# A change to a kernel

A Trainium2 kernel in Tile for eight cores. Each change is traced through the code before it is run; then its result is given, and at the end why.

## The inputs

From the reference program:

~~~python
D_MODEL = 2048
BATCH = 1
SEQ = 256
DEPTH = 1
CHUNK = 64
D_BRANCH = D_MODEL // 2
HEAD_DIM = 64
RWKV_HEADS = D_BRANCH // HEAD_DIM
ATTN_HEADS = D_BRANCH // HEAD_DIM
LORA_DECAY = 64
LORA_ICLR = 64
DECAY_SCALE = 0.606531
PAST_CHUNKS = 8
PAST = PAST_CHUNKS * CHUNK
BAND = (PAST_CHUNKS + 1) * CHUNK
REL_CLIP = 256
N_BRANCH = 2
NORM_EPS = 1e-6
GN_EPS = 64e-5
IN_SIZES = (D_BRANCH,) * 8 + (D_MODEL,) * 2
D_IN = sum(IN_SIZES)
kernel_name = "hybrid_rwkv7_chunkattn_gated_block"
_first_inputs = setup_float32
_narrow_inputs = setup_float32
~~~

The reference program's inputs, by name, type and shape, before any split over the cores:

~~~text
x: bfloat16 [1, 256, 2048]
pre_norm_g: bfloat16 [1, 2048]
post_norm_g: bfloat16 [1, 2048]
w_in: bfloat16 [1, 2048, 12288]
mu_rkv: bfloat16 [1, 3, 1024]
mu_wa: bfloat16 [1, 2, 2048]
w0: bfloat16 [1, 1024]
w1: bfloat16 [1, 2048, 64]
w2: bfloat16 [1, 64, 1024]
a0: bfloat16 [1, 1024]
a1: bfloat16 [1, 2048, 64]
a2: bfloat16 [1, 64, 1024]
k_k: bfloat16 [1, 1024]
k_a: bfloat16 [1, 1024]
r_k: bfloat16 [1, 16, 64]
ln_x_g: bfloat16 [1, 1024]
ln_x_b: bfloat16 [1, 1024]
rel_bias: bfloat16 [1, 16, 513]
w_branch_rwkv: bfloat16 [1, 1024, 2048]
w_branch_attn: bfloat16 [1, 1024, 2048]
b_merge: bfloat16 [1, 2, 2048]
w_out: bfloat16 [1, 2048, 2048]
~~~

## The kernel

This version passes the check below. Lines that stand in the diff are not repeated here, as marked.

~~~python
from concourse import mybir
import concourse.bass as bass
BF = mybir.dt.bfloat16
F = mybir.dt.float32
A = mybir.AluOpType
AF = mybir.ActivationFunctionType
X = mybir.AxisListType.X
GROUPS = [list(range(8))]
DECAY = 0.606531
def input_shard_spec():
    a = ("core_a", "core_b", "hbm")
    return {
        "mu_rkv": (None, None, a),
        "w0": (None, a), "a0": (None, a), "k_k": (None, a), "k_a": (None, a),
        "ln_x_g": (None, a), "ln_x_b": (None, a),
        "w2": (None, None, a), "a2": (None, None, a),
        "r_k": (None, a, None), "rel_bias": (None, a, None),
        "w_branch_rwkv": (None, None, a), "w_branch_attn": (None, None, a),
        "b_merge": (None, None, a), "w_out": (None, None, a),
        "post_norm_g": (None, a),
# ... lines 21 to 27 stand in the diff
    out = outs[0]
    TAGS = {"w_r": "wr", "evr": "wr", "w_k": "wk", "eva": "wk",
            "w_mr": "wmr", "evm0": "wmr", "w_ma": "wma", "evm1": "wma", "w_qa": "wqa", "evo0": "wqa", "w_ka": "wka", "evo1": "wka"}
    def T(shape, dt, name):
        return sb.tile(shape, dt, name=name, tag=TAGS.get(name, name))
    BUFS = {"c": 2, "pj": 2, "at": 2, "inv": 2}
    def PS(tag, dt=F):
        return pp.tile([128, 512 if dt == F else 1024], dt, name=tag, tag=tag, bufs=BUFS[tag])
    def mm(o, l, r, start=True, stop=True, **k):
        PE.matmul(o, l, r, start=start, stop=stop, **k)
    gm = T([12, 512], BF, "gm")
    nc.scalar.dma_start(out=gm[0:4, :], in_=ins["pre_norm_g"][0].rearrange("(q c) -> q c", q=4))
    nc.scalar.dma_start(out=gm[4:12, :], in_=ins["mu_wa"][0].rearrange("b (q c) -> (b q) c", q=4))
    xv = ins["x"][0].rearrange("(t p) d -> p t d", p=128)
    xq = [T([128, 2, 512], BF, f"x{q}") for q in range(4)]
    w1a1 = T([128, 2, 16, 64], BF, "w1a1")
    def load_x(q):
        nc.sync.dma_start(out=xq[q][:], in_=xv[:, :, 512 * q:512 * q + 512])
    load_x(0)
    for b, n in enumerate(("w1", "a1")):
        nc.sync.dma_start(out=w1a1[:, b].rearrange("p (q i) c -> p q i c", q=4),
                          in_=ins[n][0].rearrange("(q p i) c -> p q i c", q=4, p=128))
    for q in (1, 2, 3):
        load_x(q)
    pid = nc.sync.partition_id()
    rows = T([32, 128], BF, "rows")
    w2a2 = T([128, 128], BF, "w2a2")
    tiny = [(w2a2[0:64, :], ins["w2"][0]), (w2a2[64:128, :], ins["a2"][0]), (rows[0:3, :], ins["mu_rkv"][0])]
    late = []
    for i, n in enumerate(["w0", "a0", "k_k", "k_a", "ln_x_g", "ln_x_b"]):
        (tiny if i < 2 else late).append((rows[3 + i:4 + i, :], ins[n][:, :]))
    late.append((rows[9:10, :], ins["r_k"].rearrange("o h n -> o (h n)")))
    late.append((rows[10:14, :], ins["b_merge"][0].rearrange("b (t p) -> (b t) p", p=128)))
    def load_tiny(n):
        for _ in range(n):
            o, i = tiny.pop(0)
            nc.sync.dma_start(out=o, in_=i)
    wv = ins["w_in"][0].rearrange("(q p i) c -> p q i c", q=4, p=128)
    wg = {}
    def load_w(name, j):
        wg[name] = T([128, 16, 128], BF, "w_" + name)
        for q in range(4):
            nc.sync.dma_start(out=wg[name][:, 4 * q:4 * q + 4], in_=wv[:, q, :, bass.ds(pid * 128 + j * 1024, 128)])
            if tiny:
                load_tiny(1)
    load_w("k", 1)
    load_w("v", 2)
    load_w("r", 0)
    load_w("qa", 4)
    load_w("ka", 5)
    wb = {}
    def load_m(n, j):
        wg[n] = T([128, 16, 256], BF, "w_" + n)
        for q in range(4):
            nc.sync.dma_start(out=wg[n][:, 4 * q:4 * q + 4], in_=wv[:, q, :, bass.ds(pid * 256 + 8192 + j * 2048, 256)])
    def load_b(n, key):
        wb[n] = T([128, 8, 256], BF, "wb_" + n)
        nc.sync.dma_start(out=wb[n][:], in_=ins[key][0].rearrange("(r p) c -> p r c", p=128))
    load_m("ma", 1)
    bw = T([128, 2, 384], BF, "bw")
    rb = ins["rel_bias"]
    for h in range(2):
        rbv = rb[0, h:h + 1, 1:2]
        nc.sync.dma_start(out=bw[:, h, :], in_=bass.AP(rbv.tensor, rbv.offset, [[1, 128], [1, 384]]))
    load_w("va", 6)
    load_w("zr", 3)
    load_w("za", 7)
    load_b("a", "w_branch_attn")
    load_m("mr", 0)
    load_b("r", "w_branch_rwkv")
    wo = T([128, 16, 256], BF, "wo")
    nc.sync.dma_start(out=wo[:], in_=ins["w_out"][0].rearrange("(k p) c -> p k c", p=128))
    gpb = T([128, 256], BF, "gpb")
    gpv = ins["post_norm_g"]
    nc.sync.dma_start(out=gpb[:], in_=gpv[0:1, :].to_broadcast([128, 256]))
    ones = T([128, 128], BF, "ones")
    ident = T([128, 128], BF, "ident")
    V.memset(ones[:], 1.0)
    P.affine_select(ident[:], ones[:], [[-1, 128]], A.is_equal, 0.0, base=0, channel_multiplier=1)
    for o, i in late:
        P.dma_start(out=o, in_=i)
    onesb = T([128, 512], BF, "onesb")
    V.memset(onesb[:], 1.0)
    onesf = T([128, 128], F, "onesf")
    V.memset(onesf[:], 1.0)
    identf = T([128, 128], F, "identf")
    V.tensor_copy(identf[:], ident[:])
    neghalf = T([128, 2], F, "neghalf")
    V.memset(neghalf[:], -0.5)
    bones = T([128, 128], BF, "bones")
    V.memset(bones[:], 0.0)
    V.memset(bones[0:64, 0:64], 1.0)
    V.memset(bones[64:128, 64:128], 1.0)
    hsel = T([128, 2], BF, "hsel")
    V.memset(hsel[:], 0.0)
    V.memset(hsel[0:64, 0:1], 1.0)
    V.memset(hsel[64:128, 1:2], 1.0)
    zeros = T([128, 128], BF, "zeros")
    V.memset(zeros[:], 0.0)
    cmat = T([128, 128], BF, "cmat")
    V.scalar_tensor_tensor(cmat[:], bones[:], -1.0 / 64, ident[:], A.mult, A.add)
    identc2 = T([128, 2, 64], BF, "identc2")
    for i in range(2):
# ... lines 131 to 136 stand in the diff
    hT = T([128, 16, 256], BF, "hT")
    g32 = T([128, 4, 4], F, "g32")
    muwa = T([128, 2, 4, 4], BF, "muwa")
    ssq = T([128, 2, 4], F, "ssq")
    junk = T([128, 512], BF, "junk")
    junka = T([128, 512], BF, "junka")
    wd = T([128, 2, 16, 64], BF, "wd")
    lba = T([128, 257], F, "lba")
    V.memset(lba[:, 0:1], 0.0)
    E = mybir.EngineType
    warm = T([128, 2], BF, "warm")
    S.activation(warm[:], ones[:, 0:2], AF.Tanh)
    with tc.manual_schedule(engines={E.PE, E.Activation, E.DVE}):
        wps = PS("pj")
        for _ in range(6):
            mm(wps[:, 0:512], ones[:], onesb[:])
        gps = PS("c", BF)
        gpv = gps[:, 0:48].rearrange("p (i n) -> p i n", i=4)
        for i in range(4):
            PE.transpose(gpv[:, i, :], gm[0:12, i::4], ident[0:12, 0:12])
        V.tensor_copy(g32[:], gpv[:, :, 0:4].rearrange("p i q -> p q i"))
        V.tensor_copy(muwa[:], gpv[:, :, 4:12].rearrange("p i (b q) -> p b q i", b=2))
        mu16 = muwa[:].rearrange("p b q i -> p b (q i)")
        def turn(q):
            tp = PS("c" if q % 2 else "at", BF)
            tpv = tp[:].rearrange("p (k t) -> p k t", k=4)
            for i in range(4):
                for j in range(2):
                    PE.transpose(tpv[:, i, 128 * j:128 * j + 128], xq[q][:, j, i::4], ident[:])
            na = 4 if q == 0 else 2
            for i in range(na):
                S.activation(hT[:, 4 * q + i, :], tpv[:, i, :], AF.Copy, scale=g32[:, q, i:i + 1])
            return tpv[:, na:4], na
        def turn_v(q, rest):
            tpv, na = rest
            V.tensor_tensor(hT[:, 4 * q + na:4 * q + 4, :], tpv,
                            g32[:, q, na:4].unsqueeze(2).to_broadcast([128, 4 - na, 256]), A.mult)
        def stat(e, q):
            for j in range(2):
                xs_ = xq[q][:, j, :]
                if e is S:
                    S.activation(junka[:], xs_, AF.Square, accum_out=ssq[:, j, q:q + 1])
                else:
                    V.scalar_tensor_tensor(junk[:], xs_, 1.0, xs_, A.mult, A.mult, accum_out=ssq[:, j, q:q + 1])
        lp1, lp0 = PS("inv"), PS("inv")
        def lora(l, w, q):
            for k in range(4 * q, 4 * q + 4):
                for b in range(2):
                    mm(l[64 * b:64 * b + 64, 0:256], w[:, b, k, :], hT[:, k, :], start=(k == 0), stop=(k == 15))
        def warm_up(n):
            for _ in range(n):
                mm(wps[:, 0:512], ones[:], onesb[:])
        turn(0)
        warm_up(2)
        V.tensor_tensor(wd[:, 0], w1a1[:, 0], mu16[:, 0].unsqueeze(2).to_broadcast([128, 16, 64]), A.mult)
        P.tensor_tensor(wd[:, 1], w1a1[:, 1], mu16[:, 1].unsqueeze(2).to_broadcast([128, 16, 64]), A.mult)
        r1 = turn(1)
        turn_v(1, r1)
        warm_up(1)
        lora(lp0, w1a1, 0)
        r2 = turn(2)
        turn_v(2, r2)
        lora(lp0, w1a1, 1)
        r3 = turn(3)
        turn_v(3, r3)
        for q in (2, 3):
            lora(lp0, w1a1, q)
        for q in range(4):
            lora(lp1, wd, q)
        for q in (0, 1):
            stat(V, q)
        for q in (2, 3):
            stat(S, q)
        vps = PS("at", BF)
        PE.transpose(vps[:, 0:14], rows[0:14, :], ident[0:14, 0:14])
        vec = T([128, 14], F, "vec")
        V.tensor_copy(vec[:], vps[:, 0:14])
        MU = lambda i: vec[:, i:i + 1]
        KK, KA, LG, LB = vec[:, 5:6], vec[:, 6:7], vec[:, 7:8], vec[:, 8:9]
        vec2 = T([128, 10], F, "vec2")
        V.tensor_scalar(vec2[:, 0:3], vec[:, 0:3], -1.0, 1.0, A.mult, A.add)
        V.tensor_scalar(vec2[:, 3:5], vec[:, 3:5], 0.5, None, A.mult)
        V.tensor_scalar(vec2[:, 5:6], KA, 0.5, None, A.mult)
        V.tensor_scalar(vec2[:, 6:7], KA, -0.5, 1.0, A.mult, A.add)
        bmh = T([128, 4], F, "bmh")
        V.tensor_scalar(bmh[:], vec[:, 10:14], 0.5, None, A.mult)
        rkones = T([128, 128], BF, "rkones")
        V.tensor_scalar(rkones[:], bones[:], vec[:, 9:10], None, A.mult)
        rstd = T([128, 2], F, "rstd")
        V.tensor_reduce(rstd[:], ssq[:], X, A.add)
        V.tensor_scalar(rstd[:], rstd[:], 1.0 / 2048, 1e-6, A.mult, A.add)
        P.tensor_tensor(rstd[:], rstd[:], neghalf[:], A.pow)
# ... lines 229 to 256 stand in the diff
    V.tensor_tensor(lt[:], lt[:], lba[:, 0:256], A.add)
    V.tensor_tensor(lt[:], lt[:], lba[:, 1:257], A.subtract)
# ... lines 259 to 264 stand in the diff
    tw = T([128, 256], F, "tw")
# ... lines 266 to 271 stand in the diff
    L5 = T([128, 4, 65], F, "L5")
    fl = lambda t: t.rearrange("p c t -> p (c t)")
    V.tensor_tensor_scan(fl(L5[:]), fl(rst[:]), fl(lw[:]), 0.0, A.mult, A.add)
    c4 = lambda t: t.rearrange("p (c t) -> p c t", t=64)
    eP, eI, eV = (T([128, 256], BF, n) for n in ("eP", "eI", "eV"))
# ... lines 277 to 319 stand in the diff
                    cs = slice(128 * j + 64 * f, 128 * j + 64 * f + 64)
# ... lines 321 to 349 stand in the diff
            for f in range(2):
                mm(ps[HF[f], 64 * h:64 * h + 64], TT1[HF[f], j, h, :], identc2[HF[f], 0, :])
        t1 = T([128, 2, 64], BF, f"T1_{j}")
        evac(j, t1[:], ps[:, 0:128].rearrange("p (h t) -> p h t", h=2))
# ... lines 354 to 368 stand in the diff
                for f in range(2):
                    mm(tps[HF[f], 128 + 64 * h:192 + 64 * h], xs[j][HF[f], h, :], TTc[j][HF[f], h, :])
            if not last:
                for h in range(2):
                    for f in range(2):
                        mm(tps[HF[f], 64 * h:64 * h + 64], TTc[j][HF[f], h, :], xs[j][HF[f], h, :])
            tt = T([128, 2, 2, 64], BF, f"TTn{b}_{j}")
            if last:
                evac(j, tt[:, 1], tps[:, 128:256].rearrange("p (h t) -> p h t", h=2))
# ... lines 378 to 479 stand in the diff
                o = yp[HF[f], HF[h]]
                mm(o, LrkT[HF[f], j, h, :], Vn[j][HF[f], HF[h]], start=False, stop=False)
                mm(o, LrbT[HF[f], j, h, :], H[j][HF[f], h, :], start=False, stop=(j == 0 and f == 0 and h == 1))
        for f in range(2):
# ... lines 484 to 517 stand in the diff
            bt_ = T([128, n], BF, f"bias{h}{j}")
            hi = 255 + 128 * j
# ... lines 520 to 559 stand in the diff
        mm(op_[hs, 0:256], va[:, 0, hs], PT[:, h, 0, :], stop=False)
        mm(op_[hs, 128:256], va[:, 1, hs], PT[:, h, 1, 128:256], start=False)
    ya = T([128, 256], BF, "ya")
# ... lines 563 to 606 stand in the diff
        ps = PS("at")
        for q in range(16):
            mm(ps[:, 0:256], evm[:, q // 2, q % 2, :], wo[:, q, :], start=(q == 0), stop=(q == 15))
        jk = T([128, 256], BF, f"jk{j}")
        sc = T([128, 1], F, f"sc{j}")
        S.activation(jk[:], ps[:, 0:256], AF.Square, scale=0.5, accum_out=sc[:])
        V.scalar_tensor_tensor(om[:, 0:256], ps[:, 0:256], 0.5, gpb[:], A.mult, A.mult)
        V.tensor_copy(om[:, 256:257], sc[:])
        V.tensor_tensor(om[:, 257:258], sc[:], om[:, 256:257], A.subtract)
        evo = T([128, 8, 258], BF, f"evo{j}")
        _bcast(tc, evo, om[:], "R p c -> S p R c", f"o{j}")
        tot = T([128, 1], F, f"tot{j}")
        V.tensor_reduce(tot[:], evo[:, :, 256:258], mybir.AxisListType.XY, A.add)
        V.tensor_scalar(tot[:], tot[:], 1.0 / 2048, 1e-6, A.mult, A.add)
        P.tensor_tensor(tot[:], tot[:], neghalf[:, 0:1], A.pow)
        for q in range(4):
            res = T([128, 2, 256], BF, f"res{j}{q}")
            if q % 2 == 0:
                V.tensor_scalar(res[:], evo[:, 2 * q:2 * q + 2, 0:256], tot[:], None, A.mult)
            else:
                S.activation(res[:], evo[:, 2 * q:2 * q + 2, 0:256], AF.Copy, scale=tot[:])
# ... lines 628 to 643 stand in the diff
        inc = cc.remote_dma_broadcast_einops(dst[:], src, remote_sem=s, repeat=pat)
        cc.wait_inc(s, inc, acquire=[dst[:]])
~~~

## The check

Each version is built for the chip and then run in the instruction-level simulator with its race detector on. The run must end, and the outputs must be finite and agree with the reference within bounds. A version can fail by a data race, a semaphore race, a deadlock, NaN or inf, wrong values, a read of memory that it has not written, or a refusal by the build. The simulator fills memory that was never written with NaN and refuses most reads of bytes that still belong to an earlier tile. Tile gives a tile its slot at its first write; tiles of one tag take their slots in the order in which the code first writes them, while other ready work may be reordered; a deadlock over slots is found when the kernel is built.

## Change 1, to the kernel above

~~~diff
--- before.py
+++ after.py
@@ -21,7 +21,8 @@
     }
 def kernel(tc, ins, outs):
     with tc.sbuf_pool(name="sb", bufs=1) as sb, tc.psum_pool(name="ps", bufs=1) as pp:
-        _body(tc, ins, outs, sb, pp)
+        with tc.manual_schedule(engines={mybir.EngineType.PE}):
+            _body(tc, ins, outs, sb, pp)
 def _body(tc, ins, outs, sb, pp):
     nc = tc.nc
     V, S, P, PE = nc.vector, nc.scalar, nc.gpsimd, nc.tensor
@@ -131,6 +132,28 @@
         V.tensor_tensor(identc2[:, i], ident[:, 0:64], ident[:, 64:128], A.add)
     lev = [1, 2, 4, 8, 16, 32]
     lm = {}
+    I32 = mybir.dt.int32
+    ti, si, xi = (T([128, 64], I32, n) for n in ("ti", "si", "xi"))
+    P.iota(ti[:], [[1, 64]], base=0, channel_multiplier=0)
+    P.iota(si[:], [[0, 64]], base=0, channel_multiplier=1)
+    V.tensor_scalar(si[:], si[:], 63, None, A.bitwise_and)
+    V.tensor_tensor(xi[:], ti[:], si[:], A.bitwise_xor)
+    tf, sf, xf = (T([128, 64], F, n) for n in ("tf", "sf", "xf"))
+    for o_, i_ in ((tf, ti), (sf, si), (xf, xi)):
+        V.tensor_copy(o_[:], i_[:])
+    mskT = T([128, 2, 64], BF, "mskT")
+    V.tensor_tensor(mskT[:, 0, :], tf[:], sf[:], A.is_gt)
+    V.tensor_tensor(mskT[:, 1, :], tf[:], sf[:], A.is_ge)
+    cb = {}
+    for b in lev:
+        cb[b] = T([128, 64], BF, f"cb{b}")
+        V.scalar_tensor_tensor(cb[b][:], xf[:], float(b), mskT[:, 0, :], A.is_ge, A.mult)
+    for b in lev:
+        if b == 32:
+            lm[b] = cb[b]
+        else:
+            lm[b] = T([128, 64], BF, f"lm{b}")
+            V.tensor_tensor(lm[b][:], cb[b][:], cb[2 * b][:], A.subtract)
     rst = T([128, 4, 65], F, "rst")
     V.memset(rst[:], 1.0)
     V.memset(rst[:, :, 0:1], 0.0)
@@ -229,28 +252,47 @@
         dg = T([128, 2, 128], F, "dg")
         for j in range(2):
             V.tensor_scalar(dg[:, j, :], identf[:], rstd[:, j:j + 1], None, A.mult)
+    rbc = T([128, 256], F, "rbc")
+    def rbc_matmul():
         rps = PS("c")
         mm(rps[:, 0:256], onesf[:], dg[:].rearrange("p a b -> p (a b)"))
-        rbc = T([128, 256], F, "rbc")
         S.activation(rbc[:], rps[:, 0:256], AF.Copy)
-    mskT = T([128, 2, 64], BF, "mskT")
-    for i, op in ((0, A.is_gt), (1, A.is_ge)):
-        mf = T([128, 128], BF, f"mf{i}")
-        P.affine_select(mf[:], bones[:], [[1, 128]], op, 0.0, base=0, channel_multiplier=-1)
-        P.tensor_tensor(mskT[:, i, :], mf[:, 0:64], mf[:, 64:128], A.add)
-    for b in lev:
-        m = T([128, 128], BF, f"lmf{b}")
-        nb = 64 // b
-        P.memset(m[:], 0.0)
-        P.memset(m[:].rearrange("p (n h b) -> p n h b", h=2, b=b)[:, :, 1, :], 1.0)
-        m3 = m[:].rearrange("p (n c) -> p n c", c=2 * b)
-        P.affine_select(m3, m3, [[-2 * b, nb], [0, 2 * b]], A.is_ge, 0.0, base=0, channel_multiplier=1)
-        P.affine_select(m3, m3, [[2 * b, nb], [0, 2 * b]], A.is_ge, 0.0, base=b - 1, channel_multiplier=-1)
-        lm[b] = T([128, 64], BF, f"lm{b}")
-        P.tensor_tensor(lm[b][:], m[:, 0:64], m[:, 64:128], A.add)
-    def proj(ps_ap, w, c0=0):
-        for k in range(16):
-            mm(ps_ap, w[:, k, c0:c0 + 128], hT[:, k, :], start=(k == 0), stop=(k == 15))
+    queue = []
+    def fill(n):
+        while n > 0 and queue:
+            try:
+                n -= next(queue[0])
+            except StopIteration:
+                queue.pop(0)
+    def drain():
+        fill(1 << 20)
+    def gproj(w, done, c0=0):
+        ps = PS("pj")
+        for k_ in range(16):
+            mm(ps[:, 0:256], w[:, k_, c0:c0 + 128], hT[:, k_, :], start=(k_ == 0), stop=(k_ == 15))
+            if k_ < 15:
+                yield 1
+        done(ps)
+        yield 1
+    raws, shf = {}, {}
+    for n in "kvr":
+        raws[n] = T([128, 257], F, "raw_" + n)
+        V.memset(raws[n][:, 0:1], 0.0)
+    def shifted(n):
+        idx = "rkv".index(n)
+        def done(ps):
+            raw = raws[n]
+            V.tensor_tensor(raw[:, 1:257], ps[:, 0:256], rbc[:], A.mult)
+            tmp = T([128, 256], F, "tmp_" + n)
+            S.activation(tmp[:], raw[:, 1:257], AF.Copy, scale=vec2[:, idx:idx + 1])
+            shf[n] = T([128, 256], BF, "t_" + n)
+            V.scalar_tensor_tensor(shf[n][:], raw[:, 0:256], MU(idx), tmp[:], A.mult, A.add)
+        return gproj(wg[n], done)
+    queue += [shifted("k")]
+    fill(15)
+    rbc_matmul()
+    drain()
+    k = shf["k"]
     lt = T([128, 256], F, "lt")
     V.tensor_tensor(lba[:, 1:257], lp1[:, 0:256], rbc[:], A.mult)
     V.tensor_tensor(lt[:], lp0[:, 0:256], rbc[:], A.mult)
@@ -259,6 +301,13 @@
     lsb = T([128, 256], BF, "lsb")
     S.activation(lsb[0:64, :], lt[0:64, :], AF.Tanh)
     S.activation(lsb[64:128, :], lt[64:128, :], AF.Copy)
+    sq = T([128, 256], BF, "sq")
+    S.activation(sq[:], k[:], AF.Square, scale=KK)
+    kkr, kf, k2, bb = (T([128, 256], BF, n) for n in ("kkr", "kf", "k2", "bb"))
+    V.tensor_scalar(kkr[:], k[:], KK, None, A.mult)
+    queue += [shifted("v")]
+    drain()
+    v = shf["v"]
     l2 = PS("c"), PS("c")
     mm(l2[0][:, 0:256], w2a2[0:64, :], lsb[0:64, :])
     mm(l2[1][:, 0:256], w2a2[64:128, :], lsb[64:128, :])
@@ -266,6 +315,12 @@
     ta = T([128, 256], BF, "ta")
     S.activation(tw[:], l2[0][:, 0:256], AF.Tanh, scale=0.5, bias=vec2[:, 3:4])
     S.activation(ta[:], l2[1][:, 0:256], AF.Tanh, scale=0.5, bias=vec2[:, 4:5])
+    sps = PS("at")
+    for j in range(2):
+        mm(sps[:, 2 * j:2 * j + 2], sq[:, 128 * j:128 * j + 128], hsel[:])
+    nn = T([128, 4], F, "nn")
+    V.tensor_scalar(nn[:], sps[:, 0:4], 1e-24, -2.0, A.max, A.mult)
+    V.reciprocal(nn[:], nn[:])
     lw = T([128, 4, 65], F, "lw")
     V.memset(lw[:, :, 0:1], 0.0)
     V.tensor_scalar(lw[:, :, 1:65], tw[:].rearrange("p (c t) -> p c t", t=64), -DECAY / 2, -DECAY / 2, A.mult, A.add)
@@ -277,43 +332,55 @@
     PC = T([128, 4], F, "PC")
     S.activation(c4(eI[:]), L5[:, :, 1:65], AF.Exp, scale=-1.0)
     S.activation(c4(eV[:]), L5[:, :, 0:64], AF.Exp)
-    S.activation(PC[:], L5[:, :, 64], AF.Exp)
-    S.activation(c4(eP[:]), L5[:, :, 1:65], AF.Exp)
-    def shifted(n):
-        idx = "rkv".index(n)
-        ps = PS("pj")
-        proj(ps[:, 0:256], wg[n])
-        raw = T([128, 257], F, "raw_" + n)
-        V.memset(raw[:, 0:1], 0.0)
-        V.tensor_tensor(raw[:, 1:257], ps[:, 0:256], rbc[:], A.mult)
-        tmp = T([128, 256], F, "tmp_" + n)
-        S.activation(tmp[:], raw[:, 1:257], AF.Copy, scale=vec2[:, idx:idx + 1])
-        t = T([128, 256], BF, "t_" + n)
-        V.scalar_tensor_tensor(t[:], raw[:, 0:256], MU(idx), tmp[:], A.mult, A.add)
-        return t
-    k = shifted("k")
-    sq = T([128, 256], BF, "sq")
-    S.activation(sq[:], k[:], AF.Square, scale=KK)
-    sps = PS("c")
-    for j in range(2):
-        mm(sps[:, 2 * j:2 * j + 2], sq[:, 128 * j:128 * j + 128], hsel[:])
-    nn = T([128, 4], F, "nn")
-    V.tensor_scalar(nn[:], sps[:, 0:4], 1e-24, -2.0, A.max, A.mult)
-    V.reciprocal(nn[:], nn[:])
-    kkr, kf, k2, bb = (T([128, 256], BF, n) for n in ("kkr", "kf", "k2", "bb"))
-    V.tensor_scalar(kkr[:], k[:], KK, None, A.mult)
     V.tensor_scalar(kf[:], ta[:], vec2[:, 5:6], vec2[:, 6:7], A.mult, A.add)
     V.scalar_tensor_tensor(bb[:], ta[:], 1.0, kkr[:], A.add, A.mult)
     AR = T([128, 2, 256], BF, "AR")
     bt, kt, be, ke, rk = (T([128, 256], BF, n) for n in ("bt", "kt", "be", "ke", "rk"))
+    V.tensor_tensor(bt[:], bb[:], eI[:], A.mult)
     V.tensor_tensor(AR[:, 0, :], kkr[:], eV[:], A.mult)
-    V.tensor_tensor(bt[:], bb[:], eI[:], A.mult)
+    queue += [shifted("r")]
+    drain()
+    r = shf["r"]
+    qT, kT = T([128, 256], BF, "qT"), T([128, 256], BF, "kT")
+    va = T([128, 2, 128], BF, "va")
+    def done_q(ps):
+        V.scalar_tensor_tensor(qT[:], ps[:, 0:256], 0.125, rbc[:], A.mult, A.mult)
+    def done_k(ps):
+        V.tensor_tensor(kT[:], ps[:, 0:256], rbc[:], A.mult)
+    def gva():
+        for j in range(2):
+            ps = PS("pj")
+            for kb in range(16):
+                mm(ps[:, 0:128], hT[:, kb, 128 * j:128 * j + 128], wg["va"][:, kb, :], start=(kb == 0), stop=(kb == 15))
+                if kb < 15:
+                    yield 0.5
+            S.activation(va[:, j, :], ps[:, 0:128], AF.Copy, scale=rstd[:, j:j + 1])
+            yield 0.5
+    sil = {}
+    def gsilu(n):
+        def done(ps):
+            zs = T([128, 256], F, "zs_" + n)
+            V.tensor_tensor(zs[:], ps[:, 0:256], rbc[:], A.mult)
+            th = T([128, 256], F, "th_" + n)
+            S.activation(th[:], zs[:], AF.Tanh, scale=0.5)
+            sil[n] = T([128, 256], F, "sl_" + n)
+            V.scalar_tensor_tensor(sil[n][:], th[:], 1.0, zs[:], A.add, A.mult)
+        return gproj(wg[n], done)
+    tg = {n: T([128, 2, 256], F, "tg" + n) for n in ("ma", "mr")}
+    def ggate(n, ct):
+        bi = 0 if n == "mr" else 1
+        def done(ps):
+            g = T([128, 256], F, f"g{n}{ct}")
+            V.tensor_tensor(g[:], ps[:, 0:256], rbc[:], A.mult)
+            S.activation(tg[n][:, ct], g[:], AF.Tanh, scale=0.5, bias=bmh[:, 2 * bi + ct:2 * bi + ct + 1])
+        return gproj(wg[n], done, 128 * ct)
+    queue += [gproj(wg["qa"], done_q), gproj(wg["ka"], done_k), ggate("ma", 0), ggate("ma", 1), gva(), gsilu("zr"), gsilu("za"),
+              ggate("mr", 0)]
     HF = [slice(0, 64), slice(64, 128)]
-    LabT = T([128, 2, 2, 64], BF, "LabT")
-    def prod(l, i):
+    def prod(l, i, tag="c"):
         pvs = []
         for h in range(2):
-            ps = PS("c")
+            ps = PS(tag)
             pv = ps[:, 0:128].rearrange("p (j t) -> p j t", j=2)
             for j in range(2):
                 for f in range(2):
@@ -321,29 +388,94 @@
                     mm(pv[HF[f], j, :], l[HF[h], cs], AR[HF[h], i, cs])
             pvs.append(pv)
         return pvs
+    def evac(j, o, i):
+        if j:
+            S.activation(o, i, AF.Copy)
+        else:
+            V.tensor_copy(o, i)
     pvs = prod(bt, 0)
+    LabT = T([128, 2, 2, 64], BF, "LabT")
     for j in range(2):
         for h in range(2):
             n1 = nn[:, 2 * j + h:2 * j + h + 1]
-            if h == 0:
+            if j:
                 S.activation(LabT[:, j, h, :], pvs[h][:, j, :], AF.Copy, scale=n1)
             else:
                 V.tensor_scalar(LabT[:, j, h, :], pvs[h][:, j, :], n1, None, A.mult)
     LT = {}
     lab4 = LabT[:].rearrange("p j h t -> p (j h) t")
+    TT1 = T([128, 2, 2, 64], BF, "TT1")
     for b in lev:
         LT[b] = T([128, 2, 2, 64], BF, f"LT{b}")
-        e = V if b in (1, 2, 4) else P
-        e.tensor_tensor(LT[b][:].rearrange("p j h t -> p (j h) t"), lab4, lm[b][:].unsqueeze(1).to_broadcast([128, 4, 64]), A.mult)
-    TT1 = T([128, 2, 2, 64], BF, "TT1")
-    V.tensor_tensor(TT1[:].rearrange("p j h t -> p j (h t)"), LT[1][:].rearrange("p j h t -> p j (h t)"),
-                    identc2[:].rearrange("p h t -> p (h t)").unsqueeze(1).to_broadcast([128, 2, 128]), A.add)
+        V.tensor_tensor(LT[b][:].rearrange("p j h t -> p (j h) t"), lab4, lm[b][:].unsqueeze(1).to_broadcast([128, 4, 64]), A.mult)
+        if b == 1:
+            V.tensor_tensor(TT1[:].rearrange("p j h t -> p j (h t)"), LT[1][:].rearrange("p j h t -> p j (h t)"),
+                            identc2[:].rearrange("p h t -> p (h t)").unsqueeze(1).to_broadcast([128, 2, 128]), A.add)
+    S.activation(PC[:], L5[:, :, 64], AF.Exp)
+    S.activation(c4(eP[:]), L5[:, :, 1:65], AF.Exp)
+    V.tensor_tensor(k2[:], k[:], kf[:], A.mult)
+    V.tensor_tensor(kt[:], k2[:], eI[:], A.mult)
+    V.tensor_tensor(AR[:, 1, :], r[:], eP[:], A.mult)
+    pcb = PC[:].unsqueeze(2).to_broadcast([128, 4, 64])
+    P.tensor_tensor(c4(be[:]), c4(bt[:]), pcb, A.mult)
+    P.tensor_tensor(c4(ke[:]), c4(kt[:]), pcb, A.mult)
+    dps = {}
+    for c in (1, 2):
+        dps[c] = T([128, 128], BF, f"dp{c}")
+        P.tensor_scalar(dps[c][:], ident[:], PC[:, c:c + 1], None, A.mult)
+    P.tensor_tensor(rk[:], r[:], k2[:], A.mult)
+    Wm, Bn, Kn, Vn = {}, {}, {}, {}
+    LakT, LrbT, LrkT = (T([128, 2, 2, 64], BF, n) for n in ("LakT", "LrbT", "LrkT"))
+    ms = lambda i: mskT[:, i, :].unsqueeze(1).to_broadcast([128, 2, 64])
+    def side_lak():
+        pvs = prod(kt, 0)
+        for h in range(2):
+            V.tensor_tensor(LakT[:, :, h, :], pvs[h], ms(0), A.mult)
+    def side_nat(j):
+        js = slice(128 * j, 128 * j + 128)
+        tp = PS("c")
+        mm(tp[:, 0:128], v[:, js], cmat[:])
+        mm(tp[:, 128:256], AR[:, 0, js], ident[:])
+        mm(tp[:, 256:384], ke[:, js], ident[:])
+        mm(tp[:, 384:512], be[:, js], ident[:])
+        W = T([128, 2, 128], BF, f"W{j}")
+        kv = T([128, 2, 128], BF, f"kvn{j}")
+        S.activation(kv[:, 1, :], tp[:, 0:128], AF.Copy)
+        S.activation(W[:, :, 0:64], tp[:, 128:256].rearrange("p (h d) -> p h d", h=2), AF.Copy)
+        V.tensor_copy(kv[:, 0, :], tp[:, 256:384])
+        bn = T([128, 2, 64], BF, f"bn{j}")
+        for h in range(2):
+            V.tensor_scalar(bn[:, h, :], tp[:, 384 + 64 * h:448 + 64 * h], nn[:, 2 * j + h:2 * j + h + 1], None, A.mult)
+        Kn[j], Vn[j] = kv[:, 0, :], kv[:, 1, :]
+        Bn[j] = bn[:].rearrange("p h d -> p (h d)")
+        Wm[j] = W
+    def side_lv():
+        for j in range(2):
+            lv = PS("c")
+            for h in range(2):
+                for f in range(2):
+                    mm(lv[HF[f], 64 * h:64 * h + 64], LakT[HF[f], j, h, :], Vn[j][HF[f], HF[h]])
+            evac(j, Wm[j][:, :, 64:128], lv[:, 0:128].rearrange("p (h d) -> p h d", h=2))
+    def side_lrb():
+        pvs = prod(bt, 1)
+        for j in range(2):
+            for h in range(2):
+                V.scalar_tensor_tensor(LrbT[:, j, h, :], pvs[h][:, j, :], nn[:, 2 * j + h:2 * j + h + 1], mskT[:, 1, :], A.mult, A.mult)
+    def side_lrk():
+        pvs = prod(kt, 1)
+        for h in range(2):
+            V.tensor_tensor(LrkT[:, :, h, :], pvs[h], ms(1), A.mult)
+    bv = T([128, 256], F, "bv")
+    def side_bonus():
+        bps = PS("at")
+        mm(bps[:, 0:256], rkones[:], rk[:])
+        V.tensor_tensor(bv[:], bps[:, 0:256], v[:], A.mult)
+    sides = [side_lak, lambda: side_nat(0), lambda: side_nat(1), side_lv, side_lrb, side_lrk, side_bonus]
+    def side():
+        if sides:
+            sides.pop(0)()
+    fill(7)
     Tc, TTc = {}, {}
-    def evac(j, o, i):
-        if j:
-            S.activation(o, i, AF.Copy)
-        else:
-            V.tensor_copy(o, i)
     for j in range(2):
         ps = PS("inv")
         for h in range(2):
@@ -354,15 +486,20 @@
         Tc[j], TTc[j] = t1[:], TT1[:, j]
     for b in lev[1:]:
         last = b == lev[-1]
-        xs = {}
+        xs, xp = {}, {}
         for j in range(2):
-            xps = PS("inv")
-            mm(xps[:, 0:128], ident[:], identc2[:].rearrange("p h t -> p (h t)"), stop=False)
+            xp[j] = PS("inv")
+            mm(xp[j][:, 0:128], ident[:], identc2[:].rearrange("p h t -> p (h t)"), stop=False)
+        fill(2)
+        for j in range(2):
             for h in range(2):
                 for f in range(2):
-                    mm(xps[HF[f], 64 * h:64 * h + 64], LT[b][HF[f], j, h, :], Tc[j][HF[f], h, :], start=False, stop=(h == 1))
+                    mm(xp[j][HF[f], 64 * h:64 * h + 64], LT[b][HF[f], j, h, :], Tc[j][HF[f], h, :], start=False, stop=(h == 1))
             xs[j] = T([128, 2, 64], BF, f"X{b}_{j}")
-            evac(j, xs[j][:], xps[:, 0:128].rearrange("p (h t) -> p h t", h=2))
+            evac(j, xs[j][:], xp[j][:, 0:128].rearrange("p (h t) -> p h t", h=2))
+        fill(3)
+        if b > 2:
+            side()
         for j in range(2):
             tps = PS("inv")
             for h in range(2):
@@ -378,102 +515,69 @@
             else:
                 evac(j, tt[:], tps[:, 0:256].rearrange("p (a h t) -> p a h t", a=2, h=2))
             Tc[j], TTc[j] = tt[:, 0], tt[:, 1]
-    v = shifted("v")
-    V.tensor_tensor(k2[:], k[:], kf[:], A.mult)
-    V.tensor_tensor(kt[:], k2[:], eI[:], A.mult)
-    pcb = PC[:].unsqueeze(2).to_broadcast([128, 4, 64])
-    P.tensor_tensor(c4(be[:]), c4(bt[:]), pcb, A.mult)
-    P.tensor_tensor(c4(ke[:]), c4(kt[:]), pcb, A.mult)
-    r = shifted("r")
-    V.tensor_tensor(AR[:, 1, :], r[:], eP[:], A.mult)
-    P.tensor_tensor(rk[:], r[:], k2[:], A.mult)
-    Wm, Bn, Kn, Vn = {}, {}, {}, {}
-    LakT = T([128, 2, 2, 64], BF, "LakT")
-    LrbT = T([128, 2, 2, 64], BF, "LrbT")
-    LrkT = T([128, 2, 2, 64], BF, "LrkT")
-    ms = lambda i: mskT[:, i, :].unsqueeze(1).to_broadcast([128, 2, 64])
-    pvs = prod(kt, 0)
-    for h in range(2):
-        V.tensor_tensor(LakT[:, :, h, :], pvs[h], ms(0), A.mult)
-    for j in range(2):
-        js = slice(128 * j, 128 * j + 128)
-        tp = PS("c")
-        mm(tp[:, 0:128], AR[:, 0, js], ident[:])
-        mm(tp[:, 128:256], be[:, js], ident[:])
-        mm(tp[:, 256:384], ke[:, js], ident[:])
-        mm(tp[:, 384:512], v[:, js], cmat[:])
-        W = T([128, 2, 128], BF, f"W{j}")
-        kv = T([128, 2, 128], BF, f"kvn{j}")
-        S.activation(kv[:], tp[:, 256:512].rearrange("p (a b) -> p a b", a=2), AF.Copy)
-        S.activation(W[:, :, 0:64], tp[:, 0:128].rearrange("p (h d) -> p h d", h=2), AF.Copy)
-        bn = T([128, 2, 64], BF, f"bn{j}")
-        for h in range(2):
-            S.activation(bn[:, h, :], tp[:, 128 + 64 * h:192 + 64 * h], AF.Copy, scale=nn[:, 2 * j + h:2 * j + h + 1])
-        Kn[j], Vn[j] = kv[:, 0, :], kv[:, 1, :]
-        Bn[j] = bn[:].rearrange("p h d -> p (h d)")
-        Wm[j] = W
-        lv = PS("c")
-        for h in range(2):
-            for f in range(2):
-                mm(lv[HF[f], 64 * h:64 * h + 64], LakT[HF[f], j, h, :], Vn[j][HF[f], HF[h]])
-        V.tensor_copy(W[:, :, 64:128], lv[:, 0:128].rearrange("p (h d) -> p h d", h=2))
-    pvs = prod(bt, 1)
-    for j in range(2):
-        for h in range(2):
-            V.scalar_tensor_tensor(LrbT[:, j, h, :], pvs[h][:, j, :], nn[:, 2 * j + h:2 * j + h + 1], mskT[:, 1, :], A.mult, A.mult)
-    pvs = prod(kt, 1)
-    for h in range(2):
-        V.tensor_tensor(LrkT[:, :, h, :], pvs[h], ms(1), A.mult)
+        fill(1)
+        if b > 2:
+            side()
+    fill(3)
     G, H, ZT = {}, {}, {}
     flat = lambda t: t.rearrange("p h d -> p (h d)")
-    dps = {}
-    for c in (1, 2):
-        dps[c] = T([128, 128], BF, f"dp{c}")
-        P.tensor_scalar(dps[c][:], ident[:], PC[:, c:c + 1], None, A.mult)
-    for j in range(2):
-        ps = PS("c")
+    for j in range(2):
+        ps = PS("inv")
         for h in range(2):
             for f in range(2):
                 mm(ps[HF[f], 128 * h:128 * h + 128], TTc[j][HF[f], h, :], Wm[j][HF[f], h, :])
         gh = T([128, 2, 2, 64], BF, f"GH{j}")
-        gv, pv = gh[:].rearrange("p a h d -> p h a d"), ps[:, 0:256].rearrange("p (h a d) -> p h a d", h=2, a=2)
-        if j:
-            S.activation(gv, pv, AF.Copy)
-        else:
-            V.tensor_copy(gv, pv)
+        evac(j, gh[:].rearrange("p a h d -> p h a d"), ps[:, 0:256].rearrange("p (h a d) -> p h a d", h=2, a=2))
         G[j], H[j] = gh[:, 0], gh[:, 1]
-    MT, St = {}, {}
-    for c in range(3):
+    while sides:
+        side()
+    fill(2)
+    MT, St, sps_ = {}, {}, {}
+    MTv = {}
+    def m_t(c):
         j, rs = c // 2, HF[c % 2]
+        ps = PS("inv")
+        mm(ps[:, 0:128], ident[:], dps[c][:], stop=False)
+        mm(ps[:, 0:128], flat(G[j][rs]), Bn[j][rs], start=False)
+        MT[c] = T([128, 128], BF, f"MT{c}")
+        V.tensor_tensor(MT[c][:], ps[:, 0:128], bones[:], A.mult)
+    def s_local(c):
+        j, rs = c // 2, HF[c % 2]
+        sps_[c] = PS("c")
+        mm(sps_[c][:, 0:128], Bn[j][rs], flat(H[j][rs]), stop=False)
+        mm(sps_[c][:, 0:128], Kn[j][rs], Vn[j][rs], start=False, stop=(c == 0))
+    def s_step(c):
         if c > 0:
-            ps = PS("c")
-            mm(ps[:, 0:128], ident[:], dps[c][:], stop=False)
-            mm(ps[:, 0:128], flat(G[j][rs]), Bn[j][rs], start=False)
-            m = T([128, 128], BF, f"MT{c}")
-            V.tensor_tensor(m[:], ps[:, 0:128], bones[:], A.mult)
-            MT[c] = m
-        ps = PS("c")
-        mm(ps[:, 0:128], Bn[j][rs], flat(H[j][rs]), stop=False)
-        mm(ps[:, 0:128], Kn[j][rs], Vn[j][rs], start=False, stop=(c == 0))
-        if c > 0:
-            mm(ps[:, 0:128], MT[c][:], St[c][:], start=False)
-        s = T([128, 128], BF, f"St{c + 1}")
-        V.tensor_tensor(s[:], ps[:, 0:128], bones[:], A.mult)
-        St[c + 1] = s
-    for j in range(2):
+            mm(sps_[c][:, 0:128], MT[c][:], St[c][:], start=False)
+        St[c + 1] = T([128, 128], BF, f"St{c + 1}")
+        V.tensor_tensor(St[c + 1][:], sps_[c][:, 0:128], bones[:], A.mult)
+    def z_t(j):
         z = T([128, 128], BF, f"ZT{j}")
         for f in range(2):
-            zp = PS("c")
+            zp = PS("inv")
             mm(zp[:, 0:64], ident[:], AR[:, 1, 128 * j + 64 * f:128 * j + 64 * f + 64], stop=False)
             for h in range(2):
-                mm(zp[HF[h], 0:64], G[j][HF[f], h, :], LrbT[HF[f], j, h, :], start=False)
+                mm(zp[HF[h], 0:64], G[j][HF[f], h, :], LrbT[HF[f], j, h, :], start=False, stop=True)
             S.activation(z[:, HF[f]], zp[:, 0:64], AF.Copy)
         ZT[j] = z
+    s_local(0)
+    s_step(0)
+    m_t(1)
+    s_local(1)
+    m_t(2)
+    fill(3)
+    s_step(1)
+    z_t(0)
+    s_local(2)
+    fill(3)
+    s_step(2)
+    z_t(1)
+    fill(2)
     yr = T([128, 256], BF, "yr")
-    epsg = {}
-    ynT = {}
+    yps = {}
     for j in range(2):
         yp = PS("c")
+        yps[j] = yp
         mm(yp[:, 0:128], zeros[:], ident[:], stop=False)
         for f in range(2):
             for h in range(2):
@@ -484,34 +588,21 @@
             c = 2 * j + f
             if c > 0:
                 mm(yp[HF[f], 0:128], ZT[j][:, HF[f]], St[c][:], start=False)
-        gss = T([128, 2], F, f"gss{j}")
-        ysq = T([128, 2, 64], BF, f"ysq{j}")
+    gss = T([128, 2, 2], F, "gss")
+    ysq = T([128, 2, 2, 64], BF, "ysq")
+    for j in range(2):
         for h in range(2):
-            S.activation(ysq[:, h, :], yp[:, HF[h]], AF.Square, scale=0.125, accum_out=gss[:, h:h + 1])
-        V.tensor_scalar(gss[:], gss[:], 64e-5, None, A.add)
-        P.tensor_tensor(gss[:], gss[:], neghalf[:], A.pow)
-        yn = T([128, 128], BF, f"yn{j}")
-        V.tensor_scalar(yn[:, 0:64], yp[:, 0:64], gss[:, 0:1], None, A.mult)
-        S.activation(yn[:, 64:128], yp[:, 64:128], AF.Copy, scale=gss[:, 1:2])
-        ytp = PS("c", BF)
-        PE.transpose(ytp[:, 0:128], yn[:], ident[:])
-        ynT[j] = ytp
-        if j == 0:
-            zr = _silu(nc, T, PS, proj, wg, rbc, "zr")
-            bps = PS("at")
-            mm(bps[:, 0:256], rkones[:], rk[:])
-            bv = T([128, 256], F, "bv")
-            V.tensor_tensor(bv[:], bps[:, 0:256], v[:], A.mult)
-            V.scalar_tensor_tensor(bv[:], bv[:], LB, zr[:], A.add, A.mult)
-            gs = T([128, 256], F, "gs")
-            V.tensor_scalar(gs[:], zr[:], LG, None, A.mult)
-        js = slice(128 * j, 128 * j + 128)
-        t1 = T([128, 128], F, f"t1{j}")
-        V.tensor_tensor(t1[:], ytp[:, 0:128], gs[:, js], A.mult)
-        V.tensor_tensor(yr[:, js], t1[:], bv[:, js], A.add)
-    evr = T([128, 8, 256], BF, "evr")
-    _bcast(tc, evr, yr[:], "R p t -> S p R t", "r")
-    bias = {}
+            S.activation(ysq[:, j, h, :], yps[j][:, HF[h]], AF.Square, scale=0.125, accum_out=gss[:, j, h:h + 1])
+    g4 = gss[:].rearrange("p j h -> p (j h)")
+    V.tensor_scalar(g4, g4, 64e-5, None, A.add)
+    P.tensor_tensor(g4, g4, neghalf[:, 0:1].to_broadcast([128, 4]), A.pow)
+    yns = {}
+    for j in range(2):
+        yns[j] = T([128, 128], BF, f"yn{j}")
+        V.tensor_scalar(yns[j][:, 0:64], yps[j][:, 0:64], gss[:, j, 0:1], None, A.mult)
+        S.activation(yns[j][:, 64:128], yps[j][:, 64:128], AF.Copy, scale=gss[:, j, 1:2])
+    PT = T([128, 2, 2, 256], BF, "PT")
+    bias, prb = {}, {}
     for h in range(2):
         for j in range(2):
             n = 128 * (j + 1)
@@ -520,40 +611,59 @@
             P.tensor_copy(bt_[:], bw[:, h, hi - n + 1:hi + 1][:, ::-1])
             P.memset(bt_[0:64, n - 64:n], -1e30)
             bias[h, j] = bt_
-    qT, kT = T([128, 256], BF, "qT"), T([128, 256], BF, "kT")
-    ps = PS("pj")
-    proj(ps[:, 0:256], wg["qa"])
-    V.scalar_tensor_tensor(qT[:], ps[:, 0:256], 0.125, rbc[:], A.mult, A.mult)
-    ps = PS("pj")
-    proj(ps[:, 0:256], wg["ka"])
-    V.tensor_tensor(kT[:], ps[:, 0:256], rbc[:], A.mult)
-    va = T([128, 2, 128], BF, "va")
-    for j in range(2):
-        ps = PS("pj")
-        for kb in range(16):
-            mm(ps[:, 0:128], hT[:, kb, 128 * j:128 * j + 128], wg["va"][:, kb, :], start=(kb == 0), stop=(kb == 15))
-        S.activation(va[:, j, :], ps[:, 0:128], AF.Copy, scale=rstd[:, j:j + 1])
-    PT = T([128, 2, 2, 256], BF, "PT")
-    for h in range(2):
-        hs = HF[h]
-        for j in range(2):
-            n = 128 * (j + 1)
-            sp = PS("at")
-            mm(sp[:, 0:n], qT[hs, 128 * j:128 * j + 128], kT[hs, 0:n], stop=False)
-            mm(sp[:, 0:n], ident[:], bias[h, j][:], start=False)
-            mx = T([128, 1], F, f"mx{h}{j}")
-            V.tensor_reduce(mx[:], sp[:, 0:n], X, A.max, negate=True)
-            pr = T([128, n], BF, f"pr{h}{j}")
-            rsum = T([128, 1], F, f"rsum{h}{j}")
-            S.activation(pr[:], sp[:, 0:n], AF.Exp, bias=mx[:], accum_out=rsum[:])
-            V.reciprocal(rsum[:], rsum[:])
-            pn = T([128, n], BF, f"pn{h}{j}")
-            V.tensor_scalar(pn[:], pr[:], rsum[:], None, A.mult)
-            tp = PS("at", BF)
-            for kt_ in range(j + 1):
-                PE.transpose(tp[:, 128 * kt_:128 * kt_ + 128], pn[:, 128 * kt_:128 * kt_ + 128], ident[:])
-            S.activation(PT[:, h, 0:j + 1, 128 * j:128 * j + 128], tp[:, 0:n].rearrange("p (k q) -> p k q", q=128), AF.Copy)
-    za = _silu(nc, T, PS, proj, wg, rbc, "za")
+    def score(h, j):
+        hs, n = HF[h], 128 * (j + 1)
+        sp = PS("at")
+        mm(sp[:, 0:n], ident[:], bias[h, j][:], stop=False)
+        mm(sp[:, 0:n], qT[hs, 128 * j:128 * j + 128], kT[hs, 0:n], start=False)
+        mx = T([128, 1], F, f"mx{h}{j}")
+        V.tensor_reduce(mx[:], sp[:, 0:n], X, A.max, negate=True)
+        pr = T([128, n], BF, f"pr{h}{j}")
+        rsum = T([128, 1], F, f"rsum{h}{j}")
+        S.activation(pr[:], sp[:, 0:n], AF.Exp, bias=mx[:], accum_out=rsum[:])
+        V.reciprocal(rsum[:], rsum[:])
+        pn = T([128, n], BF, f"pn{h}{j}")
+        V.tensor_scalar(pn[:], pr[:], rsum[:], None, A.mult)
+        prb[h, j] = pn
+    def flip(h, j):
+        n = 128 * (j + 1)
+        tp = PS("inv", BF)
+        for kt_ in range(j + 1):
+            PE.transpose(tp[:, 128 * kt_:128 * kt_ + 128], prb[h, j][:, 128 * kt_:128 * kt_ + 128], ident[:])
+        evac(j, PT[:, h, 0:j + 1, 128 * j:128 * j + 128], tp[:, 0:n].rearrange("p (k q) -> p k q", q=128))
+    fill(8)
+    score(0, 0)
+    score(0, 1)
+    fill(10)
+    gs = T([128, 256], F, "gs")
+    for j in range(2):
+        js = slice(128 * j, 128 * j + 128)
+        ytp = PS("inv", BF)
+        PE.transpose(ytp[:, 0:128], yns[j][:], ident[:])
+        if j == 0:
+            while "zr" not in sil:
+                fill(1)
+            zr = sil["zr"]
+            V.scalar_tensor_tensor(bv[:], bv[:], LB, zr[:], A.add, A.mult)
+            V.tensor_scalar(gs[:], zr[:], LG, None, A.mult)
+        t1 = T([128, 128], F, f"t1{j}")
+        V.tensor_tensor(t1[:], ytp[:, 0:128], gs[:, js], A.mult)
+        V.tensor_tensor(yr[:, js], t1[:], bv[:, js], A.add)
+    evr = T([128, 8, 256], BF, "evr")
+    _bcast(tc, evr, yr[:], "R p t -> S p R t", "r")
+    flip(0, 0)
+    score(1, 0)
+    fill(3)
+    flip(0, 1)
+    score(1, 1)
+    fill(8)
+    flip(1, 0)
+    fill(4)
+    flip(1, 1)
+    while "za" not in sil:
+        fill(1)
+    fill(4)
+    za = sil["za"]
     op_ = PS("at")
     for h in range(2):
         hs = HF[h]
@@ -563,44 +673,36 @@
     V.scalar_tensor_tensor(ya[:], op_[:, 0:256], 0.5, za[:], A.mult, A.mult)
     eva = T([128, 8, 256], BF, "eva")
     _bcast(tc, eva, ya[:], "R p t -> S p R t", "a")
-    def gates(j):
+    drain()
+    ua = T([128, 2, 256], F, "ua")
+    def branch_a(ct):
+        ps = PS("at")
+        for R in range(8):
+            mm(ps[:, 0:256], wb["a"][:, R, 128 * ct:128 * ct + 128], eva[:, R, :], start=(R == 0), stop=(R == 7))
+        V.scalar_tensor_tensor(ua[:, ct], tg["ma"][:, ct], 1.0, ps[:, 0:256], A.add, A.mult)
+    evms = {}
+    def branch_r(j):
         js = slice(128 * j, 128 * j + 128)
-        tg = {}
-        for bi, n in ((1, "ma"), (0, "mr")):
-            ps = PS("pj")
-            pv = ps[:, 0:256].rearrange("p (c t) -> p c t", c=2)
-            for ct in range(2):
-                for k_ in range(16):
-                    mm(pv[:, ct, :], wg[n][:, k_, 128 * ct:128 * ct + 128], hT[:, k_, js], start=(k_ == 0), stop=(k_ == 15))
-            g = T([128, 2, 128], F, f"g{n}{j}")
-            V.tensor_tensor(g[:], pv, rbc[:, js].unsqueeze(1).to_broadcast([128, 2, 128]), A.mult)
-            g_ = T([128, 2, 128], F, f"tg{n}{j}")
-            for ct in range(2):
-                S.activation(g_[:, ct], g[:, ct], AF.Tanh, scale=0.5, bias=bmh[:, 2 * bi + ct:2 * bi + ct + 1])
-            tg[n] = g_
-        P.tensor_scalar(tg["mr"][:], tg["mr"][:], 0.5, 0.5, A.mult, A.add)
-        return tg
-    def branch(n, ev, j):
-        ps = PS("at")
+        ps = PS("c")
         pv = ps[:, 0:256].rearrange("p (c t) -> p c t", c=2)
         for ct in range(2):
             for R in range(8):
-                mm(pv[:, ct, :], wb[n][:, R, 128 * ct:128 * ct + 128], ev[:, R, 128 * j:128 * j + 128], start=(R == 0), stop=(R == 7))
-        return pv
-    evms = {}
-    for j in range(2):
-        tg = gates(j)
-        pa = branch("a", eva, j)
-        ua = T([128, 2, 128], F, f"ua{j}")
-        V.scalar_tensor_tensor(ua[:], tg["ma"][:], 1.0, pa, A.add, A.mult)
-        pr_ = branch("r", evr, j)
+                mm(pv[:, ct, :], wb["r"][:, R, 128 * ct:128 * ct + 128], evr[:, R, js], start=(R == 0), stop=(R == 7))
         ur = T([128, 2, 128], F, f"ur{j}")
-        V.tensor_tensor(ur[:], pr_, tg["mr"][:], A.mult)
+        V.tensor_tensor(ur[:], pv, hg[:, :, js], A.mult)
         mg = T([128, 2, 128], BF, f"mg{j}")
-        V.tensor_tensor(mg[:], ur[:], ua[:], A.add)
-        evm = T([128, 8, 2, 128], BF, f"evm{j}")
-        _bcast(tc, evm, mg[:], "R p c t -> S p R c t", f"m{j}")
-        evms[j] = evm
+        V.tensor_tensor(mg[:], ur[:], ua[:, :, js], A.add)
+        evms[j] = T([128, 8, 2, 128], BF, f"evm{j}")
+        _bcast(tc, evms[j], mg[:], "R p c t -> S p R c t", f"m{j}")
+    branch_a(0)
+    branch_a(1)
+    hg = T([128, 2, 256], F, "hg")
+    queue += [ggate("mr", 1)]
+    drain()
+    for ct in range(2):
+        P.tensor_scalar(hg[:, ct], tg["mr"][:, ct], 0.5, 0.5, A.mult, A.add)
+    branch_r(0)
+    branch_r(1)
     for j in range(2):
         evm = evms[j]
         om = T([128, 258], BF, f"om{j}")
@@ -628,16 +730,6 @@
             fr = res[:].rearrange("p r c -> p (r c)")
             V.tensor_tensor(fr, fr, xq[q][:, j, :], A.add)
             (nc.sync if q % 2 == 0 else nc.scalar).dma_start(out=out[0, 128 * j:128 * j + 128, 512 * q:512 * q + 512], in_=fr)
-def _silu(nc, T, PS, proj, wg, rbc, n):
-    ps = PS("pj")
-    proj(ps[:, 0:256], wg[n])
-    zs = T([128, 256], F, "zs_" + n)
-    nc.vector.tensor_tensor(zs[:], ps[:, 0:256], rbc[:], A.mult)
-    th = T([128, 256], F, "th_" + n)
-    nc.scalar.activation(th[:], zs[:], AF.Tanh, scale=0.5)
-    o = T([128, 256], F, "sl_" + n)
-    nc.vector.scalar_tensor_tensor(o[:], th[:], 1.0, zs[:], A.add, A.mult)
-    return o
 def _bcast(tc, dst, src, pat, stream):
     with tc.collective(replica_groups=GROUPS, shared_outs=[dst[:]], sems=1, stream=stream) as cc:
         (s,) = cc.sems
~~~

### Trace

1. The hunks, in diff order.
 - `kernel`: `_body` is wrapped in `manual_schedule` for PE, so matmuls keep code order.
 - Masks: iota and xor tiles `ti/si/xi`, `tf/sf/xf`, then `mskT`, `cb{b}`, `lm{b}`.
 - `rbc_matmul`, `queue`, `fill`, `gproj`, `shifted` replace `proj`; they use tags "c" and "pj". The old mask block goes.
 - `k`, `v`, `r` are projected earlier; `sps` moves from "c" to "at".
 - Queued: qa, ka, ma×2, va, zr, za, mr0. New name `sil`; `tg` moves up.
 - `LT` moves wholly to V; `be`, `ke`, `dps`, `rk` move up; the `side_*` functions use "c" and "at".
 - The inverse opens its two `xp` tiles in "inv" together at each level; G/M/Z tiles go to "inv", S tiles stay in "c".
 - `gss`, `ysq` merge both j; `score`, `flip`, `ytp` are reordered.
 - Gates become `tg`, `hg`, `ua`; `branch_a` and `branch_r`; `_silu` is removed.

2. Wrapper. The inner block `manual_schedule(engines={E.PE, E.Activation, E.DVE})` now nests in one that names PE. The lines that would say whether nesting is accepted are not printed, so nothing is concluded. What follows from the wrapper is that a PE instruction needing a slot freed by the result of a later PE instruction would hang. Every tag is therefore followed below.

3. Masks. `si` is p & 63, `xi` is t ^ s. `mskT[:, 0]` is t > s and `mskT[:, 1]` is t >= s. The old form kept t-p > 0 within blocks of `bones` and folded the halves, which gives the same. For b=4, `cb[4]` is (xor >= 4)·(t > s); minus `cb[8]` leaves xor in [4,8) with t > s. So t and s share an 8-block, t in its upper half and s in its lower. The old selects kept p from 8n to 8n+3 with t in the upper half: equal. For b=32, xor is at most 63, so `cb[32]` needs no subtraction; for b=16, `cb[32]` exists because the first loop ends before the second. Bitwise operands are all int32, and the Trainium skill says bit-vector mode passes raw bits for AND and XOR, with an immediate taken as a raw pattern. `63` is a Python int. The copies to F are exact. Iota is a GPSIMD job and its tiles are SBUF.

4. `fill` arithmetic. `fill(15)` on `shifted("k")` runs k_=0..14, each yielding 1. The sixteenth matmul has not been traced, so `done`, which reads `rbc`, has not run. `rbc_matmul()` then traces the write of `rbc`, and `drain()` traces matmul 15 and `done`. The write precedes the read. Column 0 of each `raws[n]` is memset; `V.scalar_tensor_tensor(shf[n][:], raw[:, 0:256], ...)` thus reads only written bytes. Indices r=0, k=1, v=2 match `vec2` columns.

5. Are queued results traced before use? Each `gproj` costs 16; `gva` is 32 halves, also 16. Units end: qa 16, ka 32, ma0 48, ma1 64, va 80, zr 96, za 112, mr0 128. Before `score(0, 0)`: 7, then five levels of 2+3+1 = 30, then 3, 2, 3, 3, 2, 8, total 58. That exceeds 32, so `qT` and `kT` exist. After `fill(10)` 68; the loop `while "zr" not in sil` carries it to 96, so `va` is complete. Then 3+8+4 gives 111 and the za loop reaches 112. Neither loop can spin, since its generator is still queued. `drain()` finishes mr0, and mr1 is queued and drained before both halves of `hg` read `tg["mr"]`.

6. Tag "pj". `wps` has no reader; each later tile is read by V or S inside its own `done`. Those reads need `rbc`, `rstd`, `bmh`, all made earlier. Only one generator runs at a time, so no later PE result is awaited. Closed.

7. Tag "inv", two slots. `lp0` and `lp1` are read into `lt` and `lba` using `rbc`, before the inverse in PE order. At level 2, `xp[0]` takes the slot of the first T1 tile, freed by `evac`; `xp[1]` the other. Both remain open while `fill(2)` writes "pj" only. `tps` for j=0 needs `xp[0]` freed by the evacuation into `xs[0]`, whose matmuls precede it. Level 32 is alike. Sides never use "inv". Then two GH tiles, `m_t(1)`, `m_t(2)`, z tiles, each read at once.

8. Do the `ytp` tiles block? `ytp` j=0 is read with `gs`, which needs `sil["zr"]`. The zr matmuls are traced after that transpose but before the next "inv" tile beyond the two slots: `ytp` j=1 takes the second, and `flip(0, 0)` the third. Its wait on `t1` needs zr matmuls already issued. No cycle.

9. Tag "c". `prod` opens two; its V or S reads follow. Seven sides are popped at levels 4 to 32 (eight calls), in the order lak, nat0, nat1, lv, lrb, lrk, bonus. `side_lv` reads `LakT`, `Vn`, `Wm`, all made before it. `s_local(1)` may hold a slot until `s_step(1)`; between them are `m_t(2)` in "inv" and fills in "pj". `s_local(2)` reuses slot 0, freed by `St[1]`. `yps[0]` waits for `St[2]`, `yps[1]` for `St[3]`, both earlier in PE order. `branch_r` then waits on `yns`, which need only V, S and P.

10. Tag "at": the tiles of `turn(0)` and `turn(2)`, `vps`, `sps`, `bps`, four scores, `op_`, `branch_a`, final tiles. `score(1, 0)` waits on reads of `score(0, 0)` by V and S. These depend on no later matmul.

11. Accumulation. `score` now starts with the full `ident`×`bias` matmul and adds q·k with `start=False` over the same partitions and columns. The Trainium skill says a start clears bits over the bank and the quadrants written, and here the first matmul covers all four. Interleaved fills write other banks. In `side_nat`, four groups each start in one bank; clearing removes bits, not data, and none accumulates. The reordered columns agree: v 0:128 to `kv[:, 1]`, AR to `W`, ke to `kv[:, 0]`, be from 384 to `bn`.

12. Two engines on one bank: `tp` is read by S and V, and `pvs` likewise. The whole-bank tracker orders same-tile engine pairs, so there is no concurrent access. Each head's row tile in `prod` has its own PSUM tile.

13. Operands. P touches only SBUF (`be`, `ke`, `dps`, `rk`, `hg`, `g4`). Each V instruction has at most one PSUM tensor: `ps` with `tg`, `pv` with `hg`, `bps` with `v`. `neghalf[:, 0:1].to_broadcast([128, 4])` reads written bytes.

14. Shared SBUF tags. `evr` follows the last `w_r` read, `eva` the last `w_k` read, `evm0` the mr1 drain, `evm1` the ma gates, `evo0` and `evo1` qa and ka. In every case the PE readers come earlier in code order, so no broadcast waits on a matmul behind it. Part of `_bcast` is left out, but its call order remains r, a, m0, m1, o0, o1.

15. Values. `sil` is still twice silu; `ua` is (tanh+1)·pa; `hg` is 0.5·tanh+0.5; `mg` is their sum as before, with the full-width gates sliced by `js`. `bv` and `gs` keep their formulas. Space grows by a few KiB (`tg`, `hg`, masks) while old mask and gate tiles go, so no sum is called for.

16. Weighing. No fault was found. The riskiest access is `ytp` j=0 in "inv", held for zr; it is closed by `while "zr" not in sil: fill(1)` before the third "inv" tile. What remains open is the nested schedule block and the builder's treatment of the integer mask operations. The forecast is a pass.

Verdict before the run: it passes the check (chance of passing: 80 in 100).

### Result

The version passed the check.

## Why change 1 passed

A near version read memory that it had not written, or went out of bounds:

~~~text
concourse.bass_interp.WorkerFailure: Worker process crashed during simulation: 1 (exit code 1), 2 (exit code 1), 3 (exit code 1), 4 (exit code 1), 5 (exit code 1), 6 (exit code 1), 7 (exit code 1), 8 (exit code 1)
Worker 1 raised RuntimeError: Attempt to read data for sbuf tensor rbc_436 (id: 74) accessed memory that's uninitialized
(The other workers' errors are in this exception's `raised`, and on stderr.)
~~~

From that version to this one:

~~~diff
--- before.py
+++ after.py
@@ -290,7 +290,8 @@
         return gproj(wg[n], done)
     queue += [shifted("k")]
+    fill(15)
+    rbc_matmul()
     drain()
     k = shf["k"]
-    rbc_matmul()
     lt = T([128, 256], F, "lt")
     V.tensor_tensor(lba[:, 1:257], lp1[:, 0:256], rbc[:], A.mult)
~~~

It could most easily have broken in the new generator order. `done` of `shifted("k")` runs `V.tensor_tensor(raw[:, 1:257], ps[:, 0:256], rbc[:], A.mult)`, while `rbc` is now written only when `rbc_matmul()` is called. The code keeps the write first. `fill(15)` takes fifteen yields, which are matmuls `k_` 0 to 14, since `yield 1` stands under `if k_ < 15`. Then `rbc_matmul()` issues its matmul and `S.activation(rbc[:], ...)`. Only `drain()` issues matmul 15 and `done(ps)`. Tile orders a read after a write that the code issued earlier.

The near version had `drain()` straight after `queue += [shifted("k")]` and `rbc_matmul()` after `k = shf["k"]`. There `done` read `rbc` before any line wrote it, and the message says so: "sbuf tensor rbc_436 ... accessed memory that's uninitialized". The rule that an unwritten read is refused comes from the check and this message. The message names the tensor, not the reading instruction; `done` is the only reader of `rbc` that the near version issues before `rbc_matmul()`, since its `drain()` runs `shifted("k")` alone.

The same order, write before read, holds elsewhere: qa and ka end at units 16 and 32, and 58 units are filled before `score(0, 0)`. `while "zr" not in sil` and `while "za" not in sil` cover the queue up to za, and the later `drain()` calls cover the two mr gates.

On a chip. No chip run of this version is shown, and a pass in the simulator leaves that open.

The trace in hindsight. Step 4 decided it: fifteen yields, then the write of `rbc`, then `done`. Step 16 instead ranked the `ytp` slot as riskiest; the near run shows that the `rbc` order was a real break point.

Step 6 is false in "Those reads need `rbc`, `rstd`, `bmh`": `bmh` goes with the activation of `g`, an SBUF tile, so the "pj" reads need only `rbc` or `rstd`. It is also false in "inside its own `done`" for `gva`, which has no `done` and reads its tiles in the generator itself. Step 9 is false in "`side_lv` reads `LakT`, `Vn`, `Wm`": it writes `Wm[j][:, :, 64:128]`. Step 15 is false in "`mg` is their sum": `mg` adds `ua` and `ur`, and `ur` is the branch product with `hg`. None of these changes a conclusion. The fill counts of step 5 (58, 68, 96, 111, 112) recount correctly.

The pass settles, for the checker, the doubts about the nested `manual_schedule` and the integer mask operations. Step 14 is false in "Part of `_bcast` is left out": the last hunk of the diff and the last two lines of the listing together print it whole.

To carry over. When straight-line projections become generators drained in pieces, count the yields up to each `done` callback and check that every tile it reads, such as `rbc`, is written by a line that runs before that point.
